# A change to a kernel

A Trainium2 kernel in Tile for eight cores. Each change is traced through the code before it is run; then its result is given, and at the end why.

## The inputs

From the reference program:

~~~python
D_MODEL = 1024
BATCH = 1
SEQ = 2048
DEPTH = 1
DIFF_HEADS = 4
DIFF_QK_DIM = 64
DIFF_V_DIM = 2 * DIFF_QK_DIM
DIFF_WIDTH = DIFF_HEADS * DIFF_V_DIM
RET_HEADS = 8
RET_QK_DIM = 64
RET_V_DIM = 64
RET_WIDTH = RET_HEADS * RET_V_DIM
MIX_WIDTH = DIFF_WIDTH + RET_WIDTH
D_FF = 4 * D_MODEL
Q_BLOCK = 128
RET_CHUNK = 128
NORM_EPS = 1e-6
IN_SIZES = (DIFF_HEADS * 2 * DIFF_QK_DIM, DIFF_HEADS * 2 * DIFF_QK_DIM, DIFF_WIDTH,
            RET_HEADS * RET_QK_DIM, RET_HEADS * RET_QK_DIM, RET_WIDTH, RET_WIDTH)
IN_WIDTH = sum(IN_SIZES)
kernel_name = 'hybrid_diffattn_retention_encoder'
_drawn_inputs = setup_float32
def setup_float32(seed: int = 0) -> dict:
    key = jax.random.key(0)
    ks = jax.random.split(key, 17)
    def nrm(k, shape, scale):
        return jax.random.normal(k, shape, jnp.float32) * scale
    base_decay = jnp.log(2.0 ** (5.0 + jnp.arange(RET_HEADS, dtype=jnp.float32)) - 1.0)
    return {
        'x': nrm(ks[0], (BATCH, SEQ, D_MODEL), 1.0),
        'norm1_g': 1.0 + nrm(ks[1], (DEPTH, D_MODEL), 0.02),
        'w_in': nrm(ks[2], (DEPTH, D_MODEL, IN_WIDTH), D_MODEL ** -0.5),
        'q_norm_g': 1.0 + nrm(ks[3], (DEPTH, DIFF_QK_DIM), 0.02),
        'k_norm_g': 1.0 + nrm(ks[4], (DEPTH, DIFF_QK_DIM), 0.02),
        'lambda_q1': nrm(ks[5], (DEPTH, DIFF_HEADS, DIFF_QK_DIM), 0.1),
        'lambda_k1': nrm(ks[6], (DEPTH, DIFF_HEADS, DIFF_QK_DIM), 0.1),
        'lambda_q2': nrm(ks[7], (DEPTH, DIFF_HEADS, DIFF_QK_DIM), 0.1),
        'lambda_k2': nrm(ks[8], (DEPTH, DIFF_HEADS, DIFF_QK_DIM), 0.1),
        'diff_out_g': 1.0 + nrm(ks[9], (DEPTH, DIFF_WIDTH), 0.02),
        'ret_decay_fwd': base_decay + nrm(ks[10], (DEPTH, RET_HEADS), 0.05),
        'ret_decay_bwd': base_decay + nrm(ks[11], (DEPTH, RET_HEADS), 0.05),
        'ret_gn_g': 1.0 + nrm(ks[12], (DEPTH, RET_WIDTH), 0.02),
        'w_out': nrm(ks[13], (DEPTH, MIX_WIDTH, D_MODEL), MIX_WIDTH ** -0.5),
        'norm2_g': 1.0 + nrm(ks[14], (DEPTH, D_MODEL), 0.02),
        'w_mlp1': nrm(ks[15], (DEPTH, D_MODEL, D_FF), D_MODEL ** -0.5),
        'w_mlp2': nrm(ks[16], (DEPTH, D_FF, D_MODEL), D_FF ** -0.5),
    }
def setup_float32(seed=0):
    import zlib
    import numpy as np
    out = dict(_drawn_inputs(seed))
    spreads = {}
    factors = {'q_norm_g': 5.002,
     'k_norm_g': 6.311,
     'diff_out_g': 5.731,
     'ret_gn_g': 7.799,
     'norm2_g': 3.509}
    for name, (base, spread) in spreads.items():
        noise = np.random.default_rng([zlib.crc32(name.encode()), seed]).standard_normal(out[name].shape)
        drawn = base * np.exp(spread * noise) if base else spread * noise
        out[name] = jnp.asarray(drawn.astype(out[name].dtype))
    for name, factor in factors.items():
        out[name] = (out[name] * factor).astype(out[name].dtype)
    return out
def setup_inputs():
    return {k: jnp.asarray(v).astype(jnp.bfloat16) for k, v in setup_float32(0).items()}
~~~

## The kernel

This version passes the check below.

~~~python
import numpy as np
import concourse.bass as bass
import concourse.tile as tile
from concourse import mybir
F32 = mybir.dt.float32
F16 = mybir.dt.float16
BF = mybir.dt.bfloat16
ACT = mybir.ActivationFunctionType
OP = mybir.AluOpType
AX = mybir.AxisListType
EPS = 1e-6
K = 1024
SIZES = {
    "x0": (2 * K, 1), "x1": (2 * K, 1), "id16": (256, 1), "idb": (256, 1), "b2k": (2 * K, 6), "b1k": (K, 4),
    "hT": (4 * K, 1), "toep": (1536, 1), "dtmp": (4 * K, 2), "D": (6 * K, 1), "kT": (2 * K, 1), "v_l": (2 * K, 1),
    "qg8": (2 * K, 1), "lamv": (2 * K, 1), "kw": (4 * K, 1), "st": (K, 1), "rkT": (2 * K, 1), "rv": (2 * K, 1),
    "qT": (2 * K, 1), "KT": (16 * K, 1), "V": (16 * K, 1), "ST": (8 * K, 1), "dist": (4352, 1), "io": (8704, 1),
    "rqT0": (2 * K, 1), "rqT1": (2 * K, 1), "rqT2": (2 * K, 1), "sil": (2 * K, 1), "ys": (4 * K, 1),
    "Pst": (2 * K, 1), "rq0": (K, 1), "rq1": (K, 1),
     "rgc0": (2 * K, 1), "rgc1": (2 * K, 1), "cl0": (2 * K, 1), "cl1": (2 * K, 1), "gr_b": (K, 1),
    "tm": (8 * K, 1), "wt": (4 * K, 1), "io2": (2 * K, 1), "Pt": (K, 8), "ss": (8 * K, 3), "e": (4 * K, 4), "et": (4 * K, 4), "cb": (4 * K, 2), "av": (2 * K, 2),
    "t1": (512, 2), "junk": (256, 2), "mix0": (2 * K, 1), "mix1": (2 * K, 1), "gd_b": (K, 1), "g2_b": (2 * K, 1),
    "ysq": (2 * K, 2), "x2_0": (4 * K, 1), "x2_1": (4 * K, 1), "h2T0": (2 * K, 1), "h2T1": (2 * K, 1),
    "o2k": (2 * K, 3), "r": (2 * K, 3), "u2T0": (8 * K, 1), "u2T1": (8 * K, 1), "ot0": (2 * K, 1), "ot1": (2 * K, 1),
    "og0": (8 * K, 1), "og1": (8 * K, 1), "og2": (8 * K, 1), "og3": (4 * K, 1), "og4": (2 * K, 1), "og5": (2 * K, 1),
    "wk": (8 * K, 1), "wv": (8 * K, 1), "wq": (8 * K, 1), "wrk": (8 * K, 1), "wrv": (8 * K, 1), "wrq": (8 * K, 1),
    "wrg": (8 * K, 1), "wo0": (8 * K, 1), "wo1": (8 * K, 1),
}
for _j in range(8):
    SIZES[f"w1_{_j}"] = (8 * K, 1)
    SIZES[f"w2_{_j}"] = (8 * K, 1)
OFFSETS = {
    "id16": 203520, "idb": 203264, "x1": 201216, "V": 184832, "x0": 182784, "gr_b": 181760, "qT": 179712,
    "dist": 175360, "KT": 158976, "hT": 154880, "rv": 152832, "rkT": 150784, "D": 144640, "wt": 140544,
    "ST": 132352, "wrq": 124160, "b1k": 120064, "b2k": 107776, "st": 106752, "v_l": 104704, "kw": 100608,
    "io2": 98560, "wrv": 90368, "kT": 88320, "qg8": 86272, "wrk": 78080, "wq": 69888, "io": 61184,
    "dtmp": 52992, "wk": 44800, "wv": 36608, "toep": 35072, "lamv": 88320, "ss": 63744, "av": 0, "e": 47360,
    "Pst": 90368, "rq1": 46336, "tm": 4096, "rq0": 92416, "et": 12288, "rqT0": 88320, "wrg": 28672,
    "Pt": 124160, "rqT2": 36864, "g2_b": 122112, "gd_b": 121088, "t1": 120064, "rgc0": 92416, "cl0": 94464,
    "rqT1": 118016, "junk": 132352, "sil": 115968, "wo0": 107776, "ys": 103680, "w1_4": 4096, "ysq": 132864,
    "wo1": 124160, "mix0": 118016, "rgc1": 28672, "cl1": 136960, "o2k": 97536, "w1_1": 30720, "x2_0": 139008,
    "w1_0": 143104, "h2T0": 118016, "cb": 176640, "w1_6": 89344, "r": 83200, "w1_7": 75008, "w1_2": 66816,
    "w1_3": 58624, "mix1": 38912, "u2T0": 151296, "x2_1": 0, "w2_5": 159488, "w1_5": 50432, "h2T1": 12288,
    "w2_2": 167680, "w2_6": 175872, "u2T1": 58624, "w2_7": 14336, "w2_0": 22528, "w2_1": 184064, "w2_3": 192256,
    "w2_4": 42240, "og0": 143104, "og1": 50432, "og2": 66816, "og3": 75008, "ot0": 136960, "ot1": 79104,
    "og4": 134912, "og5": 12288,
}
ONE = (6, 7)
ORDER = """
    I QB DX QC QNa0 QNa1 QNb0 RK00 QNc0 QNd0 QNe0 QNb1 IV RK01 QNc1 RK10 RK11 RKc1 RV00 QT0 RV01 CWX RKc0 KW01
    KG RV10 QNd1 QE0 LL0 RV11 QNe1 RVc0 S0_0 RVc1 KW00 LQ RKT0 KW10 T00_0 RKE0 WX T10_0 SP0 SPa0 S1_0 KW11 SP1
    SPb0 T01_0 RQa1 SPa1 SPb1 T11_0 X0_0 S0_1 T00_1 RKT1 PZ RKE1 RQb1 S1_1 RQc1 LL RQa0 BS T10_1 T01_1 X1_0 QT1
    X0_1 S0_2 LPp QE1 SA0 T11_1 RQb0 T00_2 RQc0 S1_2 LPd RQT0 D0_0 D1_0 T10_2 RQE0 T01_2 T11_2 P0_0 LPe IS0 LPn
    RZ_0 LG S0_3 X1_1 X0_2 ID0 P_0 IS3 T00_3 SB0 D0_1 S1_3 X1_2 ID3 T10_3 D1_1 RGa0 T01_3 RQW1 RGb0 LS C1_0 RGc0
    C2_0 D0_2 SA1 S0_4 RGm0 X0_3 T11_3 G00 IS4 G10 D1_2 G20 T00_4 RQW0 ID4 P0_1 RZ_1 P_1 IS6 T10_4 ID6 C1_1 C2_1
    RZ_2 S1_4 IS2 RGg0 P0_2 SB1 Q_0 GS0 LO0 T01_4 P_2 ID2 D0_3 IS7 S0_5 X1_3 T11_4 ID7 X0_4 C1_2 C2_2 X1_4 T00_5
    IS5 ID5 IY1 S1_5 YC1 IY2 T10_5 Q_2 D1_3 YC2 IS1 Q_1 IY3 YC3 D0_4 T01_5 S0_6 ID1 IY0 X0_5 T11_5 YC0 RGa1
    T00_6 GA0 T10_6 P0_3 RZ_3 S1_6 L14 T01_6 P_3 X1_5 GB0 D1_4 RGb1 S0_7 GC0 GD0 C1_3 LO1 C2_3 GE0 GF0 Q_3 P0_4
    KA0 GG0 T11_6 D1_5 RGc1 X0_6 RZ_4 KB0 P_4 OT0 RGm1 T00_7 S1_7 D0_5 OE0 OM000 T10_7 C1_4 OM001 T01_7 C2_4
    X1_6 OM010 T11_7 RZ_5 L11 RGg1 OA00 NB00 X0_7 OM011 OA01 NB01 X1_7 L10 P0_5 NT0 NE0 RZ_6 CB_6 L16 P_5 M04
    GA1 M00 G01 D_6 RZ_7 GB1 M01 G11 CB_7 C1_5 GC1 C2_5 D_7 GD1 G21 Q_4 NA0 P_6 Q_5 MR04 MR00 L17 GE1 C1_6 Q_6
    P_7 C1_7 GS1 L12 M06 Q_7 KA1 L13 KB1 MS00 GF1 GG1 OT1 OE1 M07 MR07 OM100 OM101 OA10 OM110 MS04 NB10 MR06
    MS06 MR01 OM111 L25 MS07 M03 MR03 L15 OA11 MS03 NB11 NT1 NE1 L22 M02 MS01 NA1 MR02 MS02 M13 M14 MR14 L26 M15
    MR13 M16 MR15 MS14 MS13 L27 L20 MS15 L21 MR16 L23 M10 M17 MR10 L24 M05 MS10 MR17 MS16 MR05 MS05 MS17 M11 M12
    MR12 MS12 MR11 MS11
""".split()
GROUP = [list(range(8))]
def input_shard_spec():
    return {"x": (None, ("core_a", "core_b", "hbm"), None)}
def _tables():
    p = np.arange(128)[:, None]
    core = np.zeros((8, 128, 56), np.float32)
    core[:, :, 48] = 256.0 * np.arange(8)[:, None]
    cross = core[:, :, :32].reshape(8, 128, 2, 2, 8)
    for c in range(8):
        for r in range(8):
            cross[c, :, 0, 0, r] = 256.0 * (c - r - 1) if r < c else 0.0
            cross[c, :, 0, 1, r] = 0.0 if r < c else -30000.0
            cross[c, :, 1, 0, r] = 256.0 * (r - c - 1) if r > c else 0.0
            cross[c, :, 1, 1, r] = 0.0 if r > c else -30000.0
    core[:, :, :32] = cross.reshape(8, 128, 32)
    rows = np.zeros((128, 4, 2), np.float32)
    for t in range(2):
        l = 128 * t + np.arange(128)
        rows[:, 0, t] = 255 - l
        rows[:, 1, t] = l
        rows[:, 2, t] = l + 1
        rows[:, 3, t] = 256 - l
    core[:, :, 32:40] = rows.reshape(1, 128, 8)
    core[:, :, 40:48] = 2.0 ** np.repeat(np.arange(4), 2)
    rel = (np.arange(384)[None, :] - p - 128).astype(np.float16)
    toep = np.concatenate([np.maximum(rel, 0), np.maximum(-rel, 0)], 1).astype(np.float16)
    ident = np.eye(128, dtype=np.float16)
    return core.reshape(8 * 128, 56), toep, ident
def kernel(tc, ins, outs):
    nc = tc.nc
    out = outs[0]
    core_np, toep_np, id_np = _tables()
    core_d = nc.inline_tensor(core_np, name="core_tab")
    toep_d = nc.inline_tensor(toep_np, name="toep_tab")
    id_d = nc.inline_tensor(id_np, name="id_tab")
    x = ins["x"]
    w_in, w_out, w1d, w2d = ins["w_in"], ins["w_out"], ins["w_mlp1"], ins["w_mlp2"]
    slopes = [2.0 ** (-2 * (h + 1)) for h in range(4)]
    V_ = nc.vector
    A_ = nc.scalar
    T_ = nc.tensor
    G_ = nc.gpsimd
    E = mybir.EngineType
    from contextlib import ExitStack
    es = ExitStack()
    with es:
        mem = es.enter_context(tc.tile_pool(name="mem", bufs=1, reuse_waits="tile"))
        small = es.enter_context(tc.tile_pool(name="small", bufs=2))
        OPS = []
        def op(name, fn):
            OPS.append((name, fn))
        def T(shape, dt, key, name=None, bufs=None):
            if key in SIZES:
                return mem.tile(shape, dt, name=name or key, tag=key, bufs=SIZES[key][1], offset=OFFSETS[key])
            return small.tile(shape, dt, name=name or key, tag=key, bufs=bufs or 2)
        psS = es.enter_context(tc.tile_pool(name="psS", bufs=3, space=bass.MemoryType.PSUM))
        psX = es.enter_context(tc.tile_pool(name="psX", bufs=1, space=bass.MemoryType.PSUM))
        es.enter_context(tc.manual_schedule(engines={E.PE, E.Activation, E.DVE, E.Pool, E.SP}))
        A_.preload_act_table_set("natural_log_exp_and_others")
        EPSB = T([128, 1], F32, "epsb")
        V_.memset(EPSB[:], EPS)
        def psx(shape, dt, name):
            return psX.tile(shape, dt, tag="x", name=name)
        def psy(shape, dt, name):
            return psX.tile(shape, dt, tag="y", name=name)
        def pss_(shape, dt, name):
            return psS.tile(shape, dt, tag="S", name=name)
        def load_w(key, src, eng=None):
            wt = T([128, 4096], BF, key)
            (eng or nc.sync).dma_start(out=wt[:].rearrange("p (k n) -> p k n", k=src.shape[1]), in_=src)
            return wt[:].rearrange("p (k n) -> p k n", k=src.shape[1])
        def win_block(key, b, eng=None):
            return load_w(key, w_in[0].rearrange("(k p) n -> p k n", p=128)[:, :, b * 512:(b + 1) * 512], eng)
        def bcast_load(name, n, eng=None):
            tl = T([128, n], BF, name + "_b")
            (eng or nc.sync).dma_start(out=tl[:], in_=ins[name][0:1, :].to_broadcast([128, n]))
            return tl
        def wo_block(d, eng=None):
            return load_w(f"wo{d}", w_out[0].rearrange("(k p) n -> p k n", p=128)[:, :, d * 512:(d + 1) * 512], eng)
        def w1_block(j, eng=None):
            return load_w(f"w1_{j}", w1d[0].rearrange("(k p) n -> p k n", p=128)[:, :, j * 512:(j + 1) * 512], eng)
        def w2_block(j):
            return load_w(f"w2_{j}", w2d[0].rearrange("(k p) n -> p k n", p=128)[:, 4 * j:4 * j + 4, :])
        def rsqrt(dst, src, n, tmp):
            A_.activation(tmp, src, ACT.Ln, scale=1.0 / n, bias=EPSB[:, 0:1])
            A_.activation(dst, tmp, ACT.Exp, scale=-0.5)
        avs, ssqs, x2s, U, H, lazy, wo, w1, w2 = [None, None], [None, None], {}, [dict() for _ in range(8)], {}, {}, {}, {}, {}
        def L(key, shape, dt):
            if key not in lazy:
                lazy[key] = T(shape, dt, key)
            return lazy[key]
        def call(f, *args, key=None):
            def g():
                r = f(*[H[a] if isinstance(a, str) else a for a in args])
                if key:
                    H[key] = r
            return g
        def ys_():
            return L("ys", [128, 2, 8, 64], F32)
        def sil_():
            return L("sil", [128, 2, 512], BF)
        def gd_():
            return L("gd_b", [128, 512], BF)
        def g2_():
            return L("g2_b", [128, 1024], BF)
        def rqT_(i):
            return L(f"rqT{i}", [128, 4, 256], BF)
        def v8(ap):
            return ap.rearrange("p (h e) -> p h e", h=8)
        def rq_(t):
            return L(f"rq{t}", [128, 512], BF)
        def rgc_(t):
            return L(f"rgc{t}", [128, 512], F32)
        def cl_(t):
            return L(f"cl{t}", [128, 512], F32)
        def mix_(t):
            return L(f"mix{t}", [128, 1024], BF)
        def x2_(t):
            x2s[t] = L(f"x2_{t}", [128, 1024], F32)
            return x2s[t]
        def h2T_(t):
            return L(f"h2T{t}", [128, 8, 128], BF)
        def u2T_(t):
            return L(f"u2T{t}", [128, 32, 128], BF)
        def proj_half(ps, w, t, half):
            for k in range(4 * half, 4 * half + 4):
                T_.matmul(ps[:], lhsT=hT[:, k, t * 128:(t + 1) * 128], rhs=w[:, k, :], start=(k == 0), stop=(k == 7))
            return ps
        def rq_w(d):
            G_.tensor_tensor(rqT_(1 + d)[:], rqT_(0)[:], wt[:, d], OP.mult)
        def rq_T(i):
            pt = psx([128, 4, 256], BF, "prq")
            for pr in range(4):
                for t in range(2):
                    src = rq_(t)
                    T_.transpose(pt[:, pr, t * 128:(t + 1) * 128], src[:, pr * 128:(pr + 1) * 128], idb[:])
            return pt
        def rq_c(i, pt):
            A_.copy(rqT_(i)[:], pt[:])
        def pst_zero():
            G_.memset(L("Pst", [128, 2, 4, 128], BF)[:], 0.0)
        tms = {}
        def states_a(d):
            tm = tms[d] = T([128, 8, 4, 64], F32, "tm")
            G_.tensor_tensor(tm[:], ST[:, :, d * 256:(d + 1) * 256].rearrange("p r (a e) -> p r a e", a=4),
                             cw[:, d].unsqueeze(3).to_broadcast([128, 8, 4, 64]), OP.mult)
        def states_s(d):
            tm = tms[d]
            for n in (4, 2):
                G_.tensor_tensor(tm[:, 0:n], tm[:, 0:n], tm[:, n:2 * n], OP.add)
            for hh in range(2):
                sl = slice(64 * hh, 64 * hh + 64)
                G_.tensor_tensor(lazy["Pst"][sl, d, :, 64 * hh:64 * hh + 64], tm[sl, 0], tm[sl, 1], OP.add)
        Pts = {}
        def intra_s(pr, hh):
            sl = slice(64 * hh, 64 * hh + 64)
            ps = psx([128, 2, 256], F32, "pss")
            for jt in range(2):
                T_.matmul(ps[:, jt, :], lhsT=rkT[sl, pr, jt * 128:(jt + 1) * 128], rhs=rqT_(0)[sl, pr, :],
                          start=True, stop=True)
            return ps
        def intra_d(pr, hh, ps):
            Pt = T([128, 2, 256], BF, "Pt")
            Pts[pr, hh] = Pt
            for jt in range(2):
                V_.tensor_tensor(Pt[:, jt, :], ps[:, jt, :],
                                 D[:, 2 * pr + hh, (1 - jt) * 128:(1 - jt) * 128 + 256], OP.mult)
        def intra_y(pr):
            ps = psy([128, 2, 2, 64], F32, "psy")
            for t in range(2):
                tsl = slice(t * 128, (t + 1) * 128)
                for d in range(2):
                    T_.matmul(ps[:, t].rearrange("p a e -> p (a e)"), lhsT=rqT_(1 + d)[:, pr, tsl],
                              rhs=lazy["Pst"][:, d, pr, :], start=(d == 0), stop=False)
                for hh in range(2):
                    h = 2 * pr + hh
                    for jt in range(2):
                        T_.matmul(ps[:, t, hh, :], lhsT=Pts[pr, hh][:, jt, tsl],
                                  rhs=rv[:, jt, h * 64:(h + 1) * 64], start=False, stop=(jt == 1 and hh == 1))
            return ps
        def y_c(pr, ps):
            A_.copy(ys_()[:, :, 2 * pr:2 * pr + 2, :], ps[:])
        def gn_1(t):
            mu = H[f"mu{t}"] = T([128, 8], F32, "mu")
            V_.tensor_reduce(mu[:], ys_()[:, t], AX.X, OP.add)
            V_.tensor_scalar(mu[:], mu[:], -1.0 / 64, None, OP.mult)
        def gn_2(t):
            G_.tensor_tensor(ys_()[:, t], ys_()[:, t], H[f"mu{t}"][:].unsqueeze(2).to_broadcast([128, 8, 64]), OP.add)
        def gn_3(t):
            sq = T([128, 8, 64], F32, "ysq")
            G_.tensor_tensor(sq[:], ys_()[:, t], ys_()[:, t], OP.mult)
            return sq
        def gn_b(t, sq):
            vs = T([128, 8], F32, "vs")
            V_.tensor_reduce(vs[:], sq[:], AX.X, OP.add)
            return vs
        def gn_4(t, vs):
            l1 = T([128, 8], F32, "vl1")
            rs = H[f"grs{t}"] = T([128, 8], F32, "vrs")
            rsqrt(rs[:], vs[:], 64, l1[:])
        def gn_5(t):
            G_.tensor_tensor(ys_()[:, t], ys_()[:, t], H[f"grs{t}"][:].unsqueeze(2).to_broadcast([128, 8, 64]), OP.mult)
        def gn_6(t):
            G_.tensor_tensor(mix_(t)[:, 512:1024], ys_()[:, t].rearrange("p h e -> p (h e)"), sil_()[:, t, :], OP.mult)
        def close_a(t):
            l1 = T([128, 4], F32, "al1")
            rs = T([128, 4], F32, "ars")
            rsqrt(rs[:], ssqs[t][:], 128, l1[:])
            return rs
        def close_b(t, rs):
            V_.tensor_scalar(rs[:], rs[:], 0.8, None, OP.mult)
            for h in range(4):
                V_.scalar_tensor_tensor(mix_(t)[:, h * 128:(h + 1) * 128], avs[t][:, h, :], rs[:, h:h + 1],
                                        gd_()[:, h * 128:(h + 1) * 128], OP.mult, OP.mult)
        def op_T(t):
            pt = psx([128, 8, 128], BF, "ptm")
            for k in range(8):
                T_.transpose(pt[:, k, :], mix_(t)[:, k * 128:(k + 1) * 128], idb[:])
            return pt
        def op_e(t, pt):
            mT = T([128, 8, 128], BF, "o2k", name="mT")
            A_.copy(mT[:], pt[:])
            return mT
        def op_mm(t, mT, d, hf, res):
            if hf == 0:
                H[f"pw{t}{d}"] = {"x": psx, "y": psy}[H_RES[res]]([128, 512], F32, "pw")
            for k in range(4 * hf, 4 * hf + 4):
                T_.matmul(H[f"pw{t}{d}"][:], lhsT=mT[:, k, :], rhs=wo[d][:, k, :], start=(k == 0), stop=(k == 7))
        H_RES = {0: "x", 1: "y"}
        def op_add(t, d):
            V_.tensor_tensor(x2_(t)[:, d * 512:(d + 1) * 512], H[f"pw{t}{d}"][:], xs[t][:, d * 512:(d + 1) * 512], OP.add)
        def norm2_a(t):
            sq = T([128, 1024], BF, "o2k", name="sq2")
            ss = T([128, 1], F32, "ss2")
            A_.activation(sq[:], x2s[t][:], ACT.Square, accum_out=ss[:])
            l1 = T([128, 1], F32, "l2")
            ir = H[f"ir{t}"] = T([128, 1], F32, "ir2")
            A_.activation(l1[:], ss[:], ACT.Ln, scale=1.0 / 1024, bias=EPSB[:, 0:1])
            A_.activation(ir[:], l1[:], ACT.Exp, scale=-1.0)
        def norm2_b(t, d):
            if d == 0:
                H[f"hn{t}"] = T([128, 1024], BF, "o2k", name="hn2")
            sl = slice(512 * d, 512 * d + 512)
            V_.tensor_tensor(H[f"hn{t}"][:, sl], x2s[t][:, sl], g2_()[:, sl], OP.mult)
        def norm2_T1(t):
            pt = H[f"nt{t}"] = psx([128, 8, 128], BF, "pth")
            for k in range(8):
                T_.transpose(pt[:, k, :], H[f"hn{t}"][:, k * 128:(k + 1) * 128], idb[:])
        def norm2_T2(t):
            A_.copy(h2T_(t)[:], H[f"nt{t}"][:])
        def u2(t, k, n):
            return u2T_(t)[:, k:k + n, :]
        def mlp1_mm(t, j):
            pu = pss_([128, 4, 128], F32, "pu")
            for f in range(4):
                for k in range(8):
                    T_.matmul(pu[:, f, :], lhsT=w1[j][:, k, f * 128:(f + 1) * 128], rhs=h2T_(t)[:, k, :],
                              start=(k == 0), stop=(k == 7))
            return pu
        def mlp1_r(j, pu):
            r = T([128, 4, 128], F32, "r")
            A_.activation(r[:], pu[:], ACT.Relu)
            return r
        def mlp1_s(t, j, r):
            G_.tensor_tensor(u2(t, 4 * j, 4), r[:], r[:], OP.mult)
        def q_sq(t):
            sq = H[f"qsq{t}"] = T([128, 512], F32, "b2k", name="qsq", bufs=6)
            A_.activation(sq[:], psq[:, t, :], ACT.Square)
        def q_sum(t):
            ss = H[f"qss{t}"] = T([128, 8], F32, "qss")
            V_.tensor_reduce(ss[:], H[f"qsq{t}"][:].rearrange("p (g d) -> p g d", g=8), AX.X, OP.add)
        def q_rs(t):
            l1 = T([128, 8], F32, "ql1")
            rs = H[f"qrs{t}"] = T([128, 8], F32, "qrs")
            rsqrt(rs[:], H[f"qss{t}"][:], 64, l1[:])
        def q_n(t):
            nn = H[f"qnn{t}"] = T([128, 8, 64], F32, "b2k", name="qnn", bufs=6)
            V_.tensor_tensor(nn[:], psq[:, t, :].rearrange("p (g d) -> p g d", g=8),
                             H[f"qrs{t}"][:].unsqueeze(2).to_broadcast([128, 8, 64]), OP.mult)
        def q_g(t):
            nh = T([128, 8, 64], F16, "b1k", name="qnh", bufs=4)
            V_.tensor_tensor(nh[:], H[f"qnn{t}"][:], qg8[:], OP.mult)
            H[f"nq{t}"] = nh[:].rearrange("p g d -> p (g d)")
        def hd_T(key, dt, ident, bank):
            def g():
                pt = H["pt" + key] = bank([128, 4, 128], dt, "ptr")
                src = H[key]
                for pr in range(4):
                    T_.transpose(pt[:, pr, :], src[:, pr * 128:(pr + 1) * 128], ident()[:])
            return g
        def hd_c(key, dst, t):
            return lambda: A_.copy(dst()[:, :, t * 128:(t + 1) * 128], H["pt" + key][:])
        def rk_c(t):
            rk = T([128, 512], BF, "b1k", name="rk", bufs=4)
            A_.mul(rk[:], H["psrk"][:, t, :], 0.125)
            H[f"rk{t}"] = rk[:]
        def kw_(d, t):
            G_.tensor_tensor(kw[:, d, t], v8(H[f"rk{t}"]), rowsw[:, d, t, :].unsqueeze(2).to_broadcast([128, 8, 64]), OP.mult)
        def proj2(key, w, t, hf):
            def g():
                if (t, hf) == (0, 0):
                    H[key] = pss_([128, 2, 512], F32, key)
                project_t(H[key], w(), t, range(4 * hf, 4 * hf + 4))
            return g
        def lam_load():
            lamv = H["lamv"] = T([128, 4, 256], BF, "lamv")
            for i, n in enumerate(["lambda_q1", "lambda_k1", "lambda_q2", "lambda_k2"]):
                nc.sync.dma_start(
                    out=lamv[:, i, :], in_=ins[n][0:1].rearrange("o h d -> o (h d)").to_broadcast([128, 256]))
            nc.sync.dma_start(out=gr[:], in_=ins["ret_gn_g"][0:1, :].to_broadcast([128, 512]))
        def lam_p():
            lamv = H["lamv"]
            lp = H["lp"] = T([128, 2, 256], F32, "b2k", name="lp", bufs=6)
            for i in range(2):
                G_.tensor_tensor(lp[:, i, :], lamv[:, 2 * i, :], lamv[:, 2 * i + 1, :], OP.mult)
        def lam_d():
            ls = H["ls"] = T([128, 8], F32, "ls")
            V_.tensor_reduce(ls[:], H["lp"][:].rearrange("p a (h d) -> p (a h) d", h=4), AX.X, OP.add)
        def lam_e():
            le = H["le"] = T([128, 8], F32, "le")
            A_.activation(le[:], H["ls"][:], ACT.Exp)
        def lam_n():
            V_.scalar_tensor_tensor(nlam[:], H["le"][:, 4:8], -0.2, H["le"][:, 0:4], OP.add, OP.subtract)
        def st_mm(d):
            pst = H[f"st{d}"] = (psx, psy)[d]([128, 4, 128], F32, "pst")
            for pr in range(4):
                for t in range(2):
                    T_.matmul(pst[:, pr, :], lhsT=kw[:, d, t, 2 * pr:2 * pr + 2, :].rearrange("p a e -> p (a e)"),
                              rhs=rv[:, t, pr * 128:(pr + 1) * 128], start=(t == 0), stop=(t == 1))
        def st_a(d):
            A_.copy(st[0:64, d], H[f"st{d}"][0:64, :, 0:64])
        def st_b(d):
            V_.tensor_copy(st[64:128, d], H[f"st{d}"][64:128, :, 64:128])
        def k_here():
            cc.wait_inc(cc.sems[0], inc_k, acquire=[KT[:]])
        def st_send():
            inc_s = bcast(2, ST[:], st[:].rearrange("p d r e -> p (d r e)"))
            cc.wait_inc(cc.sems[1], inc_v, acquire=[V[:]])
            cc.wait_inc(cc.sems[2], inc_s, acquire=[ST[:]])
            cc_cm.__exit__(None, None, None)
        def mlp1_v(t, j, r):
            V_.tensor_tensor(u2(t, 4 * j, 4), r[:], r[:], OP.mult)
        def late_gains():
            nc.sync.dma_start(out=gd_()[:], in_=ins["diff_out_g"][0:1, :].to_broadcast([128, 512]))
            nc.sync.dma_start(out=g2_()[:], in_=ins["norm2_g"][0:1, :].to_broadcast([128, 1024]))
        op("I", lambda: None)
        op("IV", lambda: None)
        op("QB", lambda: project_t(psq, wq, 0, range(4, 8)))
        op("QC", lambda: project_t(psq, wq, 1))
        for t in range(2):
            op(f"QNa{t}", call(q_sq, t))
            op(f"QNb{t}", call(q_sum, t))
            op(f"QNc{t}", call(q_rs, t))
            op(f"QNd{t}", call(q_n, t))
            op(f"QNe{t}", call(q_g, t))
            op(f"QT{t}", hd_T(f"nq{t}", F16, lambda: id16, (psx, psy)[t]))
            op(f"QE{t}", hd_c(f"nq{t}", lambda: qT, t))
            for hf in range(2):
                op(f"RK{t}{hf}", proj2("psrk", lambda: wrk, t, hf))
                op(f"RV{t}{hf}", proj2("psrv", lambda: wrv, t, hf))
            op(f"RKc{t}", call(rk_c, t))
            op(f"RKT{t}", hd_T(f"rk{t}", BF, lambda: idb, psy))
            op(f"RKE{t}", hd_c(f"rk{t}", lambda: rkT, t))
            op(f"RVc{t}", lambda t=t: A_.copy(rv[:, t, :], H["psrv"][:, t, :]))
            for d in range(2):
                op(f"KW{d}{t}", call(kw_, d, t))
        for d in range(2):
            op(f"SP{d}", call(st_mm, d))
            op(f"SPa{d}", call(st_a, d))
            op(f"SPb{d}", call(st_b, d))
        op("CWX", lambda: A_.activation(cw[:], cw[:], ACT.Exp))
        op("KG", k_here)
        op("BS", st_send)
        op("LL0", lam_load)
        op("LL", lambda: None)
        op("LPp", lam_p)
        op("LPd", lam_d)
        op("LPe", lam_e)
        op("LPn", lam_n)
        op("LQ", lambda: None)
        for u in range(8):
            def unit(u):
                t, h = divmod(u, 4)
                off = 128 - 128 * t
                d = U[u]
                def smm(c, half, j):
                    r = half * 4 + 2 * j
                    sl = slice(64 * c, 64 * c + 64)
                    T_.matmul(d["pp", c, half][:, j, :], lhsT=qT[sl, h, t * 128:(t + 1) * 128],
                              rhs=KT[sl, r:r + 2, h * 256:(h + 1) * 256], start=True, stop=True)
                def s0():
                    for c in range(2):
                        d["pp", c, 0] = pss_([128, 2, 512], F32, "pp")
                    for j in range(2):
                        for c in range(2):
                            smm(c, 0, j)
                def s1():
                    for c in range(2):
                        d["pp", c, 1] = pss_([128, 2, 512], F32, "pp")
                    for j in range(2):
                        for c in range(2):
                            smm(c, 1, j)
                def ttr(c, half):
                    def g():
                        if c == 0 and half == 0:
                            d["negm"] = T([128, 2, 2], F32, "negm", bufs=4)
                            d["Z"] = T([128, 2], F32, "Z", bufs=4)
                            if h == 0:
                                avs[t] = T([128, 4, 128], F32, "av")
                                ssqs[t] = T([128, 4], F32, "ssq")
                        if half == 0:
                            d["ss", c] = T([128, 2048], F32, "ss")
                        negm = d["negm"]
                        V_.tensor_tensor_reduce(
                            d["ss", c][:, half * 1024:(half + 1) * 1024], d["pp", c, half][:].rearrange("p a b -> p (a b)"),
                            dist[:, off + half * 1024:off + (half + 1) * 1024], slopes[h],
                            3.0e38 if half == 0 else negm[:, c, 0:1], OP.add, OP.min, negm[:, c, half:half + 1])
                    return g
                def expo(c):
                    def g():
                        d["e", c] = T([128, 2048], F16, "e")
                        A_.activation(d["e", c][:], d["ss", c][:], ACT.Exp, bias=d["negm"][:, c, 1:2], scale=-1.0,
                                      accum_out=d["Z"][:, c:c + 1])
                    return g
                one = u in ONE
                def rz():
                    z, r = d["Z"], T([128, 2], F32, "rz", bufs=6)
                    d["rz"] = r
                    V_.reciprocal(r[:], z[:])
                    if one:
                        V_.scalar_tensor_tensor(r[:, 1:2], r[:, 1:2], nlam[:, h:h + 1], z[:, 0:1], OP.mult, OP.mult)
                    else:
                        V_.tensor_tensor(r[:, 1:2], r[:, 1:2], nlam[:, h:h + 1], OP.mult)
                def comb():
                    d["cb"] = T([128, 2048], BF, "cb")
                    V_.scalar_tensor_tensor(d["cb"][:], d["e", 1][:], d["rz"][:, 1:2], d["e", 0][:], OP.mult, OP.add)
                def turn(c):
                    def g():
                        src = d["cb"] if one else d["e", c]
                        d["et", c] = T([128, 16, 128], BF if one else F16, "et")
                        nc.sync.dma_start_transpose(d["et", c][:], src[:])
                    return g
                def pv(c):
                    def g():
                        if c == 0:
                            d["po"] = psy([128, 2, 128], F32, "po")
                        for kt in range(16):
                            T_.matmul(d["po"][:, c, :], lhsT=d["et", c][:, kt, :],
                                      rhs=V[:, kt // 2, (kt % 2) * 512 + h * 128:(kt % 2) * 512 + (h + 1) * 128],
                                      start=(kt == 0), stop=(kt == 15))
                    return g
                def c1():
                    if one:
                        dst = avs[t][:, h, :]
                    else:
                        d["t1"] = T([128, 128], F32, "t1")
                        dst = d["t1"][:]
                    A_.activation(dst, d["po"][:, 0, :], ACT.Copy, scale=d["rz"][:, 0:1])
                def c2():
                    V_.scalar_tensor_tensor(avs[t][:, h, :], d["po"][:, 1, :], d["rz"][:, 1:2], d["t1"][:], OP.mult, OP.add)
                def sq():
                    junk = T([128, 128], BF, "junk")
                    A_.activation(junk[:], avs[t][:, h, :], ACT.Square, accum_out=ssqs[t][:, h:h + 1])
                p = 10 * u if u < 4 else 1000 + 10 * u
                prev = f"T11_{u - 1}" if u else ""
                op(f"S0_{u}", s0)
                op(f"S1_{u}", s1)
                op(f"T00_{u}", ttr(0, 0))
                op(f"T10_{u}", ttr(1, 0))
                op(f"T01_{u}", ttr(0, 1))
                op(f"T11_{u}", ttr(1, 1))
                for c in range(2):
                    op(f"X{c}_{u}", expo(c))
                op(f"RZ_{u}", rz)
                if u in ONE:
                    op(f"CB_{u}", comb)
                    op(f"D_{u}", turn(0))
                    op(f"P_{u}", pv(0))
                    op(f"C1_{u}", c1)
                    op(f"Q_{u}", sq)
                else:
                    for c in range(2):
                        op(f"D{c}_{u}", turn(c))
                    op(f"P0_{u}", pv(0))
                    op(f"P_{u}", pv(1))
                    op(f"C1_{u}", c1)
                    op(f"C2_{u}", c2)
                    op(f"Q_{u}", sq)
            unit(u)
        def half(w, t, key, first):
            def g():
                if first:
                    H[key] = psx([128, 512], F32, "pp1")
                proj_half(H[key], H[w], t, 0 if first else 1)
            return g
        for t in range(2):
            op(f"RQa{t}", half("wrq", t, "prq", True))
            op(f"RQb{t}", half("wrq", t, "prq", False))
            op(f"RQc{t}", lambda t=t: A_.copy(rq_(t)[:], H["prq"][:]))
        op("RQT0", call(rq_T, 0, key="ptq"))
        op("RQE0", call(rq_c, 0, "ptq"))
        for d in range(2):
            op(f"RQW{d}", call(rq_w, d))
        def wrg_load():
            H["wrg"] = win_block("wrg", 6)
        op("LG", wrg_load)
        for t in range(2):
            op(f"RGa{t}", half("wrg", t, "prg", True))
            op(f"RGb{t}", half("wrg", t, "prg", False))
            op(f"RGc{t}", lambda t=t: A_.copy(rgc_(t)[:], H["prg"][:]))
            op(f"RGm{t}", lambda t=t: G_.tensor_scalar(cl_(t)[:], rgc_(t)[:], -80.0, None, OP.max))
            op(f"RGg{t}", lambda t=t: G_.tensor_tensor(rgc_(t)[:], rgc_(t)[:], gr[:], OP.mult))
            for n in range(3):
                kw_ = [dict(scale=-1.0), dict(bias=1.0), dict(scale=-1.0)][n]
                fn = ACT.Ln if n == 1 else ACT.Exp
                op(f"G{n}{t}", lambda t=t, fn=fn, kw_=kw_: A_.activation(cl_(t)[:], cl_(t)[:], fn, **kw_))
            op(f"GS{t}", lambda t=t: G_.tensor_tensor(sil_()[:, t, :], cl_(t)[:], rgc_(t)[:], OP.mult))
        op("DX", lambda: d_exp(1))
        op("WX", lambda: [wt_exp(i) for i in (5, 6, 7)])
        op("PZ", pst_zero)
        for d in range(2):
            op(f"SA{d}", call(states_a, d))
            op(f"SB{d}", call(states_s, d))
        for pr in range(4):
            for hh in range(2):
                k = 2 * pr + hh
                op(f"IS{k}", call(intra_s, pr, hh, key="is"))
                op(f"ID{k}", call(intra_d, pr, hh, "is"))
            op(f"IY{pr}", call(intra_y, pr, key="iy"))
            op(f"YC{pr}", call(y_c, pr, "iy"))
        yc = "YC0 YC1 YC2 YC3"
        for t in range(2):
            b = 56 + 10 * t
            op(f"GA{t}", call(gn_1, t))
            op(f"GB{t}", call(gn_2, t))
            op(f"GC{t}", call(gn_3, t, key=f"gsq{t}"))
            op(f"GD{t}", call(gn_b, t, f"gsq{t}", key=f"gv{t}"))
            op(f"GE{t}", call(gn_4, t, f"gv{t}"))
            op(f"GF{t}", call(gn_5, t))
            op(f"GG{t}", call(gn_6, t))
            q = " ".join(f"Q_{4 * t + h}" for h in range(4))
            b = 52 + 38 * t
            op(f"KA{t}", call(close_a, t, key=f"rs{t}"))
            op(f"KB{t}", call(close_b, t, f"rs{t}"))
            b = 60 + 31 * t
            op(f"OT{t}", call(op_T, t, key=f"ot{t}"))
            op(f"OE{t}", call(op_e, t, f"ot{t}", key=f"m{t}"))
            for d in range(2):
                res = "xy"[d]
                for hf in range(2):
                    op(f"OM{t}{d}{hf}", call(op_mm, t, f"m{t}", d, hf, "xy".index(res)))
                op(f"OA{t}{d}", call(op_add, t, d))
            op(f"NA{t}", call(norm2_a, t))
            for d in range(2):
                op(f"NB{t}{d}", call(norm2_b, t, d))
            op(f"NT{t}", call(norm2_T1, t))
            op(f"NE{t}", call(norm2_T2, t))
        for t in range(2):
            for j in range(8):
                b = 95 + j + 100 * t
                op(f"M{t}{j}", call(mlp1_mm, t, j, key=f"pu{t}{j}"))
                op(f"MR{t}{j}", call(mlp1_r, j, f"pu{t}{j}", key=f"mr{t}{j}"))
                if t == 0:
                    op(f"MS{t}{j}", call(mlp1_s, t, j, f"mr{t}{j}"))
                else:
                    op(f"MS{t}{j}", call(mlp1_v, t, j, f"mr{t}{j}"))
        def load_2(j):
            return lambda: w2.update({j: w2_block(j)})
        def load_o(d):
            return lambda: wo.update({d: wo_block(d)})
        def load_1(j):
            return lambda: w1.update({j: w1_block(j)})
        for d in range(2):
            op(f"LO{d}", load_o(d))
        op("LS", late_gains)
        for j in range(8):
            op(f"L1{j}", load_1(j))
        for j in range(8):
            op(f"L2{j}", load_2(j))
        by_name = dict(OPS)
        plan = [by_name[n] for n in ORDER]
        warm = T([128, 512], BF, "b2k", name="warm", bufs=6)
        V_.memset(warm[:], 0.0)
        pw = pss_([128, 2, 512], F32, "pwarm")
        for i in range(13):
            T_.matmul(pw[:, i % 2, :], lhsT=warm[:, 0:128], rhs=warm[:], start=True, stop=True)
        xs = [T([128, 1024], BF, f"x{t}") for t in range(2)]
        nc.sync.dma_start(out=xs[0][:], in_=x[0, 0:128, :])
        nc.sync.dma_start(out=xs[1][:], in_=x[0, 128:256, :])
        id16 = T([128, 128], F16, "id16")
        nc.sync.dma_start(out=id16[:], in_=id_d[:, :])
        g1 = T([128, 1024], BF, "b2k", name="g1", bufs=6)
        nc.sync.dma_start(out=g1[:], in_=ins["norm1_g"][0:1, :].to_broadcast([128, 1024]))
        pid = G_.partition_id()
        core = T([128, 56], F32, "core")
        G_.dma_start(out=core[:], in_=core_d[bass.ds(pid * 128, 128), :])
        io = T([128, 2176], F32, "io")
        G_.iota(io[:], [[-1, 2176]], base=128, channel_multiplier=1, allow_small_or_imprecise_dtypes=True)
        io2 = T([128, 2, 256], F32, "io2")
        G_.iota(io2[:, 0], [[1, 256]], base=1, channel_multiplier=0, allow_small_or_imprecise_dtypes=True)
        G_.iota(io2[:, 1], [[-1, 256]], base=256, channel_multiplier=0, allow_small_or_imprecise_dtypes=True)
        wk = win_block("wk", 1)
        dec = T([128, 2, 8], BF, "dec")
        nc.sync.dma_start(out=dec[:, 0, :], in_=ins["ret_decay_fwd"][0:1, :].to_broadcast([128, 8]))
        nc.sync.dma_start(out=dec[:, 1, :], in_=ins["ret_decay_bwd"][0:1, :].to_broadcast([128, 8]))
        toep = T([128, 768], F16, "toep")
        nc.sync.dma_start(out=toep[:], in_=toep_d[:, :])
        wv = win_block("wv", 2)
        qn = bcast_load("q_norm_g", 64)
        kn = bcast_load("k_norm_g", 64)
        wq = win_block("wq", 0)
        wrk = win_block("wrk", 4)
        wrv = win_block("wrv", 5)
        hT = T([128, 8, 256], F16, "hT")
        ss1 = T([128, 2], F32, "ss1")
        l1 = T([128, 2], F32, "l1")
        rs1 = T([128, 2], F32, "rs1")
        sqa = T([128, 1024], BF, "b2k", name="sqa", bufs=6)
        sqb = T([128, 1024], BF, "b2k", name="sqb", bufs=6)
        A_.activation(sqa[:], xs[0][:], ACT.Square, accum_out=ss1[:, 0:1])
        V_.tensor_tensor_reduce(sqb[:], xs[1][:], xs[1][:], 1.0, 0.0, OP.mult, OP.add, ss1[:, 1:2])
        rsqrt(rs1[:, 0:1], ss1[:, 0:1], 1024, l1[:, 0:1])
        rsqrt(rs1[:, 1:2], ss1[:, 1:2], 1024, l1[:, 1:2])
        for t in range(2):
            hn = T([128, 1024], F16, "b2k", name="hn", bufs=6)
            V_.scalar_tensor_tensor(hn[:], xs[t][:], rs1[:, t:t + 1], g1[:], OP.mult, OP.mult)
            pt = (psx, psy)[t]([128, 8, 128], F16, "pt")
            for k in range(8):
                T_.transpose(pt[:, k, :], hn[:, k * 128:(k + 1) * 128], id16[:])
            A_.copy(hT[:, :, t * 128:(t + 1) * 128], pt[:])
        idb = T([128, 128], BF, "idb")
        V_.tensor_copy(idb[:], id16[:])
        lg = T([128, 2, 8], F32, "lg")
        ab = T([128, 16], F32, "ab")
        decf = dec[:].rearrange("p a h -> p (a h)")
        lgf = lg[:].rearrange("p a h -> p (a h)")
        V_.scalar_tensor_tensor(ab[:], decf, -1.0, decf, OP.mult, OP.max)
        A_.activation(ab[:], ab[:], ACT.Exp, scale=-1.0)
        A_.activation(ab[:], ab[:], ACT.Ln, bias=1.0)
        V_.scalar_tensor_tensor(lgf, decf, 0.0, ab[:], OP.min, OP.subtract)
        dist = T([128, 2176], F16, "dist")
        A_.activation(dist[:], io[:], ACT.Abs, bias=core[:, 48:49])
        def project_t(ps, w, t, ks=range(8)):
            for k in ks:
                T_.matmul(ps[:, t, :], lhsT=hT[:, k, t * 128:(t + 1) * 128], rhs=w[:, k, :],
                          start=(k == 0), stop=(k == 7))
        def qk_norm(ps, t, fill):
            sq = T([128, 512], F32, "b2k", name="qsq", bufs=6)
            A_.activation(sq[:], ps[:, t, :], ACT.Square)
            fill()
            ss = T([128, 8], F32, "qss")
            V_.tensor_reduce(ss[:], sq[:].rearrange("p (g d) -> p g d", g=8), AX.X, OP.add)
            l1 = T([128, 8], F32, "ql1")
            rs = T([128, 8], F32, "qrs")
            rsqrt(rs[:], ss[:], 64, l1[:])
            nh = T([128, 8, 64], F16, "b1k", name="qnh", bufs=4)
            V_.tensor_tensor(rs[:], rs[:], core[:, 40:48], OP.mult)
            V_.tensor_tensor(nh[:], ps[:, t, :].rearrange("p (g d) -> p g d", g=8),
                             rs[:].unsqueeze(2).to_broadcast([128, 8, 64]), OP.mult)
            return nh[:].rearrange("p g d -> p (g d)")
        def heads_T(src, dst, t, dt, ident):
            pt = (psx, psy)[t]([128, 4, 128], dt, "ptr")
            for pr in range(4):
                T_.transpose(pt[:, pr, :], src[:, pr * 128:(pr + 1) * 128], ident[:])
            A_.copy(dst[:, :, t * 128:(t + 1) * 128], pt[:])
        KT = T([128, 8, 1024], F16, "KT")
        V = T([128, 8, 1024], BF, "V")
        ST = T([128, 8, 512], BF, "ST")
        cc_cm = tc.collective(replica_groups=GROUP, shared_outs=[KT[:], V[:], ST[:]], sems=3)
        cc = cc_cm.__enter__()
        def bcast(i, dst, src):
            return cc.remote_dma_broadcast_einops(dst, src, remote_sem=cc.sems[i], repeat="R p f -> S p R f")
        D = T([128, 8, 384], F16, "D")
        def tb(i, blk):
            return toep[:, i * 384 + blk * 128:i * 384 + blk * 128 + 128].unsqueeze(1).to_broadcast([128, 8, 128])
        def lb(d):
            return lg[:, d, :].unsqueeze(2).to_broadcast([128, 8, 128])
        V_.tensor_tensor(D[:, :, 0:128], tb(1, 0), lb(1), OP.mult)
        V_.tensor_tensor(D[:, :, 256:384], tb(0, 2), lb(0), OP.mult)
        lgc = T([128, 2, 4], F32, "lgc")
        for d in range(2):
            for hh in range(2):
                sl = slice(64 * hh, 64 * hh + 64)
                V_.tensor_copy(lgc[sl, d], lg[sl, d, :].rearrange("p (a b) -> p b a", b=2)[:, hh, :])
        wt = T([128, 2, 4, 256], F16, "wt")
        def wt_exp(i):
            d, pr = divmod(i, 4)
            A_.activation(wt[:, d, pr, :], io2[:, d, :], ACT.Exp, scale=lgc[:, d, pr:pr + 1])
        def d_exp(blk):
            A_.activation(D[:, :, blk * 128:blk * 128 + 128], D[:, :, blk * 128:blk * 128 + 128], ACT.Exp)
        rowsw = T([128, 4, 2, 8], F32, "rowsw")
        rv5 = rowsw[:].rearrange("p (k d) t h -> p k d t h", d=2)
        rows5 = core[:, 32:40].rearrange("p (k d t) -> p k d t", d=2, t=2)
        for d in range(2):
            for k in range(2):
                G_.tensor_tensor(rv5[:, k, d], lg[:, d:d + 1, :].to_broadcast([128, 2, 8]),
                                 rows5[:, k, d, :].unsqueeze(2).to_broadcast([128, 2, 8]), OP.mult)
        A_.activation(rowsw[:], rowsw[:], ACT.Exp)
        d1, d2 = (T([128, 8, 128], F32, "dtmp") for _ in range(2))
        G_.tensor_tensor(d1[:], tb(0, 1), lb(0), OP.mult)
        G_.tensor_tensor(d2[:], tb(1, 1), lb(1), OP.mult)
        G_.tensor_tensor(D[:, :, 128:256], d1[:], d2[:], OP.add)
        kT = T([128, 4, 256], F16, "kT")
        v_l = T([128, 2, 512], BF, "v_l")
        psk = pss_([128, 2, 512], F32, "psk")
        project_t(psk, wk, 0)
        project_t(psk, wk, 1)
        wt_exp(0)
        nk0 = qk_norm(psk, 0, lambda: [wt_exp(i) for i in (1, 2)])
        d_exp(0)
        nk1 = qk_norm(psk, 1, lambda: [wt_exp(i) for i in (3, 4)])
        psv = pss_([128, 2, 512], F32, "psv")
        project_t(psv, wv, 0)
        project_t(psv, wv, 1, range(4))
        heads_T(nk0, kT, 0, F16, id16)
        project_t(psv, wv, 1, range(4, 8))
        psq = pss_([128, 2, 512], F32, "psq")
        project_t(psq, wq, 0, range(4))
        d_exp(2)
        heads_T(nk1, kT, 1, F16, id16)
        inc_k = bcast(0, KT[:], kT[:].rearrange("p h s -> p (h s)"))
        qgk = T([128, 64], F32, "qgk")
        V_.tensor_tensor(qgk[:], qn[:], kn[:], OP.mult)
        qg8 = T([128, 8, 64], F32, "qg8")
        for h in range(4):
            V_.tensor_scalar(qg8[:, 2 * h:2 * h + 2, :], qgk[:].unsqueeze(1).to_broadcast([128, 2, 64]),
                             -0.5 * 2.0 ** h, None, OP.mult)
        A_.copy(v_l[:], psv[:])
        inc_v = bcast(1, V[:], v_l[:].rearrange("p t n -> p (t n)"))
        H["wrq"] = win_block("wrq", 3, A_)
        ctc = core[:, 0:32].rearrange("p (d a r) -> p d a r", d=2, a=2)
        cw = T([128, 2, 8, 4], F32, "cw")
        for d in range(2):
            for hh in range(2):
                sl = slice(64 * hh, 64 * hh + 64)
                lgv = lg[sl, d, :].rearrange("p (a b) -> p b a", b=2)[:, hh:hh + 1, :]
                G_.tensor_tensor(cw[sl, d], ctc[sl, d, 0, :].unsqueeze(2).to_broadcast([64, 8, 4]),
                                 lgv.to_broadcast([64, 8, 4]), OP.mult)
                G_.tensor_tensor(cw[sl, d], cw[sl, d], ctc[sl, d, 1, :].unsqueeze(2).to_broadcast([64, 8, 4]), OP.add)
        qT = T([128, 4, 256], F16, "qT")
        rkT = T([128, 4, 256], BF, "rkT")
        kw = T([128, 2, 2, 8, 64], BF, "kw")
        rv = T([128, 2, 512], BF, "rv")
        st = T([128, 2, 4, 64], BF, "st")
        gr = T([128, 512], BF, "gr_b")
        nlam = T([128, 4], F32, "nlam")
        for o in plan:
            o()
        outv = out[0].rearrange("(r t p) n -> t p r n", r=8, t=2)
        ots = [T([128, 1024], BF, f"ot{t}") for t in range(2)]
        pieces = [(0, 0, 512), (0, 512, 512), (1, 0, 512), (1, 512, 256), (1, 768, 128), (1, 896, 128)]
        ogs = [T([128, 8, n], BF, f"og{i}") for i, (_, _, n) in enumerate(pieces)]
        with tc.collective(replica_groups=GROUP, shared_outs=[o[:] for o in ogs], sems=len(pieces)) as c2:
            for i, (t, c0, n) in enumerate(pieces):
                po = pss_([128, 512], F32, "pm")
                for k in range(32):
                    T_.matmul(po[:, 0:n], lhsT=u2(t, k, 1)[:, 0, :], rhs=w2[k // 4][:, k % 4, c0:c0 + n],
                              start=(k == 0), stop=(k == 31))
                V_.scalar_tensor_tensor(ots[t][:, c0:c0 + n], po[:, 0:n], H[f"ir{t}"][:, 0:1], x2s[t][:, c0:c0 + n], OP.mult, OP.add)
                inc = c2.remote_dma_broadcast_einops(ogs[i][:], ots[t][:, c0:c0 + n], remote_sem=c2.sems[i],
                                                     repeat="R p f -> S p R f")
                c2.wait_inc(c2.sems[i], inc, acquire=[ogs[i][:]])
                nc.sync.dma_start(out=outv[t][:, :, c0:c0 + n], in_=ogs[i][:])
~~~

## The check

Each version is built for the chip and then run in the instruction-level simulator with its race detector on. The run must end, and the outputs must be finite and agree with the reference within bounds. A version can fail by a data race, a semaphore race, a deadlock, NaN or inf, wrong values, a read of memory that it has not written, or a refusal by the build. The simulator fills memory that was never written with NaN and refuses most reads of bytes that still belong to an earlier tile. Tile gives a tile its slot at its first write; tiles of one tag take their slots in the order in which the code first writes them, while other ready work may be reordered; a deadlock over slots is found when the kernel is built.

## Change 1, to the kernel above

~~~diff
--- before.py
+++ after.py
@@ -576,11 +576,10 @@
             op(f"RGc{t}", lambda t=t: A_.copy(rgc_(t)[:], H["prg"][:]))
             op(f"RGm{t}", lambda t=t: G_.tensor_scalar(cl_(t)[:], rgc_(t)[:], -80.0, None, OP.max))
             op(f"RGg{t}", lambda t=t: G_.tensor_tensor(rgc_(t)[:], rgc_(t)[:], gr[:], OP.mult))
-            for n in range(3):
-                kw_ = [dict(scale=-1.0), dict(bias=1.0), dict(scale=-1.0)][n]
-                fn = ACT.Ln if n == 1 else ACT.Exp
-                op(f"G{n}{t}", lambda t=t, fn=fn, kw_=kw_: A_.activation(cl_(t)[:], cl_(t)[:], fn, **kw_))
-            op(f"GS{t}", lambda t=t: G_.tensor_tensor(sil_()[:, t, :], cl_(t)[:], rgc_(t)[:], OP.mult))
+            op(f"G0{t}", lambda t=t: A_.activation(cl_(t)[:], cl_(t)[:], ACT.Exp, scale=-1.0))
+            op(f"G1{t}", lambda t=t: G_.tensor_scalar(cl_(t)[:], cl_(t)[:], 1.0, None, OP.add))
+            op(f"G2{t}", lambda: None)
+            op(f"GS{t}", lambda t=t: G_.tensor_tensor(sil_()[:, t, :], rgc_(t)[:], cl_(t)[:], OP.divide))
         op("DX", lambda: d_exp(1))
         op("WX", lambda: [wt_exp(i) for i in (5, 6, 7)])
         op("PZ", pst_zero)
~~~

### Trace

1. The hunk, by line.
 - The three-trip loop making `G0{t}`, `G1{t}`, `G2{t}` on ScalarE goes, and with it the name `kw_` bound there.
 - `G0{t}` is now written out: Exp with scale -1 in place on `cl{t}`, [128, 512] F32.
 - `G1{t}` becomes a GpSimd `tensor_scalar` adding 1.0 in place on `cl{t}`.
 - `G2{t}` becomes an empty function.
 - `GS{t}` keeps `sil[:, t, :]` (BF) as output, swaps the inputs to `rgc{t}`, `cl{t}`, and uses `OP.divide`.
 - No PSUM bank, pool tag, offset or collective semaphore is altered.

2. Names. `plan = [by_name[n] for n in ORDER]` needs `G00 G10 G20 G01 G11 G21`. The f-strings register `G00`, `G01`, `G10`, `G11`, `G20`, `G21`, so every lookup succeeds and the empty ones are called harmlessly. Was the removed `kw_` used later? `op(f"KW{d}{t}", call(kw_, d, t))` ran earlier and captured the function by value; no later printed line reads `kw_`. `t=t` binds each trip's value. Closed.

3. Arithmetic. Let g be the projection. `RGm` writes cl = max(g, -80), and `RGg` writes rgc = g·gr.
 - Before: Exp(-cl), then Ln(1+·), then Exp(-·) gives 1/(1+e^-cl), multiplied by rgc.
 - Now: e^-cl, plus 1, then rgc/(1+e^-cl).
 - At g = 0: e^0 = 1, divisor 2, result rgc/2; both versions agree.
 - At g = -80: e^80 is about 5.5e34, below the fp32 limit 3.4e38, so no inf; the quotient is tiny and finite.
 - At g = +100: e^-100 is at or near zero, and the divisor is 1.
 
 The divisor is never below 1, so no division by zero. Is the operand order right? In `V_.scalar_tensor_tensor(lgf, decf, 0.0, ab[:], OP.min, OP.subtract)` the earlier operand is the minuend, the form log-sigmoid needs. With that convention the new call is rgc over cl. Two table evaluations are also dropped, so accuracy does not suffer.

4. Order for t = 0. ORDER has `RGa0 ... RGb0 ... RGc0`, `RGm0`, `G00`, `G10`, `G20`, `RGg0`, `GS0`. The chain on cl0 is Pool write (`RGm0`), ACT read/write (`G00`), Pool read/write (`G10`), Pool read (`GS0`). ACT to Pool crosses engines; Tile tracks tile accesses and emits the waits. `RGg0` overwrites rgc0 after `RGm0` has read it and before `GS0`. Does the Pool-to-Pool pair on cl0 need care? The Trainium skill's GPSIMD page warns about reading partitions another core wrote. Both instructions cover partitions 0-127 with identical mapping, so core k reads only its own 16. Tile's dependency covers the pair.

5. Order for t = 1. `RGm1`, `RGg1`, then `G01`, `GB1`, `G11`, `GC1`, `G21`, `GS1`. `G11` now sits between `GB1` and `GC1` on Pool. Can the wait on `G01` close a cycle? `G01` needs `RGm1`, issued on Pool much earlier. `GB1` needs `GA1` on DVE, also earlier. `GC1` follows `G11`, and `GD1` follows `GC1`. Every new edge points backwards in the written order, and manual scheduling of the engines keeps that order, so no cycle arises.

6. Slots. cl0 occupies 94464-96512, rgc0 92416-94464; cl1 136960-139008, rgc1 28672-30720. First writes remain `RGm` and `RGc`; last reads remain `GS`. Later overlapping tiles: w1_6 at 89344-97536 is loaded by `L16`, after `GS0`; w2_0 at 22528-30720 by `L20`, after `GS1`; ot0 at 136960 is written after the plan. Thus no tile is reclaimed before the new last use. Closed.

7. Legality. All operands are SBUF, so the Pool ban on PSUM is not touched. `G1` has the form of `RGm`: an immediate scalar and F32 data. `OP.divide` on Pool is new: every printed Pool arithmetic call uses mult, add or max. The Trainium skill does not say whether GpSimd `tensor_tensor` accepts divide; it describes a software loop per element there, which does not settle it. This remains open, as a possible refusal by the build.

8. ACT tables. The remaining `Exp` is in the preloaded set, and removed `Ln` calls leave nothing waiting: tile semaphores are generated from the actual accesses, so no stale count survives.

9. Forecast. Values, order, slots and names hold on the printed lines. The riskiest new access is the `GS` divide reading cl after the Pool add; its ordering closes through Tile's dependency. The one residual risk is the builder refusing divide on GpSimd, which is possible and not shown. A pass is the likelier result.

Verdict before the run: it passes the check (chance of passing: 69 in 100).

### Result

The version was refused by the build.

~~~text
AssertionError: tensor_tensor on nc.gpsimd: divide with in0 dt.float32, in1 dt.float32 and out dt.bfloat16 has no Pool-engine datapath: with a floating-point out the Pool engine runs only pow, or add, subtract and mult on floating-point inputs (neuron-cc: NCC_IBIR766 "the Pool engine only supports pow/add/subtract/mult for float TensorTensor", or NCC_IXCG966 / NCC_IXCG083 when in0 is a 32- or 64-bit integer); use nc.vector.tensor_tensor
~~~

## Trying a fix

Step 7 left this refusal open. The message's in0 and in1 float32 are `rgc{t}` and `cl{t}`; its bfloat16 out is `sil`. The changed `GS{t}` line sets it off for both t. The divide must leave Pool; the Pool add in `G1{t}` is a `tensor_scalar` and stays.

~~~diff
--- before.py
+++ after.py
@@ -580,5 +580,5 @@
             op(f"G1{t}", lambda t=t: G_.tensor_scalar(cl_(t)[:], cl_(t)[:], 1.0, None, OP.add))
             op(f"G2{t}", lambda: None)
-            op(f"GS{t}", lambda t=t: G_.tensor_tensor(sil_()[:, t, :], rgc_(t)[:], cl_(t)[:], OP.divide))
+            op(f"GS{t}", lambda t=t: V_.tensor_tensor(sil_()[:, t, :], rgc_(t)[:], cl_(t)[:], OP.divide))
         op("DX", lambda: d_exp(1))
         op("WX", lambda: [wt_exp(i) for i in (5, 6, 7)])
~~~

VectorE is the engine the message names, and the quotient, operands and slots stay the same. `GS0` and `GS1` now wait on Pool's `RGg` and `G1`, all earlier in ORDER, and `GG` on Pool reads `sil` later, so no cycle forms. The remaining risks are a second refusal, of the divide on VectorE or of the immediate add on Pool, hidden by the first. Both look small, so a pass is likely. Chance of passing: 87 in 100.

The patched version stopped with an error in the simulator.

~~~text
concourse.bass_interp.WorkerFailure: Worker process crashed during simulation: 1 (exit code 1), 2 (exit code 1), 3 (exit code 1), 4 (exit code 1), 5 (exit code 1), 7 (exit code 1), 8 (exit code 1)
Worker 1 raised NotImplementedError: DVE TensorTensor wait:S[Pool_88]>=36 out=[dt.bfloat16@sil_822_set:[[1024, 128], [1, 512]]] in=[dt.float32@rgc0_703_set:[[512, 128], [1, 512]], dt.float32@cl0_716_set:[[512, 128], [1, 512]]] op=AluOpType.divide  update:S[DVE_88]++1 layer=timed_kernel: divide has no VectorE implementation on trn2 (neuron-cc rejects it); use GpSimd
(The other workers' errors are in this exception's `raised`, and on stderr.)
~~~

### A second try, on top of the first

The build's refusal is gone, but the patch fell short: it only moved `OP.divide` to an engine that cannot run it either. Worker 1 names a DVE TensorTensor with inputs `rgc0` and `cl0` in float32 and out `sil` in bfloat16, which is the patched `GS0`, and says that divide has no VectorE implementation on trn2. Pool refuses it for a floating-point out, so no engine takes this divide; `GS1` has the same form. The repair must supply rgc/(1 + e^-cl) without it. After `G1{t}`, `cl{t}` holds the divisor, and the change left `G2{t}` empty between `G1{t}` and `GS{t}` in ORDER. `V_.reciprocal`, already used in `rz`, can invert `cl{t}` there, and `GS{t}` can then multiply on Pool, which the first message allows. The dropped `Ln` and second `Exp` stay dropped.

~~~diff
--- before.py
+++ after.py
@@ -579,6 +579,6 @@
             op(f"G0{t}", lambda t=t: A_.activation(cl_(t)[:], cl_(t)[:], ACT.Exp, scale=-1.0))
             op(f"G1{t}", lambda t=t: G_.tensor_scalar(cl_(t)[:], cl_(t)[:], 1.0, None, OP.add))
-            op(f"G2{t}", lambda: None)
-            op(f"GS{t}", lambda t=t: V_.tensor_tensor(sil_()[:, t, :], rgc_(t)[:], cl_(t)[:], OP.divide))
+            op(f"G2{t}", lambda t=t: V_.reciprocal(cl_(t)[:], cl_(t)[:]))
+            op(f"GS{t}", lambda t=t: G_.tensor_tensor(sil_()[:, t, :], cl_(t)[:], rgc_(t)[:], OP.mult))
         op("DX", lambda: d_exp(1))
         op("WX", lambda: [wt_exp(i) for i in (5, 6, 7)])
~~~

No divide remains. The divisor lies between 1 and about 5.5e34, so its reciprocal is finite and at least about 1.8e-35, a normal float32. `G2{t}` on DVE waits for the Pool add `G1{t}`, and `GS{t}` on Pool waits for `G2{t}`; both edges point backwards in ORDER, so no cycle forms. No tile or slot is added. The in-place reciprocal is the only new form, a small risk. Chance of passing: 93 in 100.

The patched version passed the check.

The pass confirms that the Pool add in `G1{t}`, the in-place `V_.reciprocal` and the Pool mult work together; the version was not run on a chip. The patch cures the fault for the check. It gives up the single divide and puts two more instructions on VectorE's queue. As for "no engine takes this divide": the runs tried only Pool and VectorE. The code shows no other divide.

## Why change 1 failed

The rule comes from the build's message: with a floating-point output, a Pool `tensor_tensor` runs only pow, or add, subtract and mult on floating-point inputs. The second message adds that VectorE has no tensor-tensor divide on trn2. Before the change both rules were kept, because `cl` already held the sigmoid, made by Exp, Ln and Exp on ScalarE, and `GS{t}` only multiplied.

On a chip. The build refuses this version, so no program exists and nothing reaches a chip.

The trace in hindsight. Step 9 went wrong in its weighing. Step 7 had rightly noted that "`OP.divide` on Pool is new: every printed Pool arithmetic call uses mult, add or max" and left the point open; step 9 still forecast a pass, which the verdict put at 69. A legality question that decides the build was treated as a residual risk.

The evidence was printed: every Pool `tensor_tensor` in the kernel is mult or add, the only Pool max is a `tensor_scalar`, and the old code formed the sigmoid as `Exp(-Ln(1 + e))` on ScalarE and left Pool only a multiply. That detour was a reason to doubt divide, though not a proof.

The first try weighed the same kind of question too lightly. It took the message's "use nc.vector.tensor_tensor" as leave to divide on VectorE, where no printed call divides.

The findings of steps 2 to 6 on names, the e^80 range, the ORDER positions and the last uses before `L16` and `L20` hold on recount. Step 7 compared `G1` with `RGm`, which shows the form but not that add is accepted. The patched version, which keeps that add, passed and settles it for the check.

To carry over. When a change gives a GpSimd `tensor_tensor` a new operation, check that operation with its dtypes against what Pool runs: by the message, with a floating-point output only pow, or add, subtract and mult on floating-point inputs. An operation that no printed Pool `tensor_tensor` uses should weigh heavily in the forecast while its legality is open. Another engine named in a refusal has to be checked for the same operation: VectorE has no tensor-tensor divide on trn2 either, while `V_.reciprocal` followed by a mult passed.
